# A change to a kernel

A Trainium2 kernel in raw Bass. Each change is traced through the code before it is run; then its result is given, and at the end why.

## The inputs

From the reference program:

~~~python
D_MODEL = 1024
BATCH = 1
SEQ = 512
DEPTH = 1
GDN_HEADS = 8
GDN_HEAD_DIM = 128
GDN_WIDTH = GDN_HEADS * GDN_HEAD_DIM
GDN_CONV = 4
GDN_CHUNK = 64
SC_WIDTH = D_MODEL
SC_CONV = 3
N_EXPERTS = 32
TOP_K = 4
D_FF = D_MODEL
SWIGLU_LIMIT = 7.0
SWIGLU_ALPHA = 1.702
MOE_BLOCK = 128
NORM_EPS = 1e-6
IN_SPLITS = (3 * GDN_WIDTH, GDN_WIDTH, GDN_HEADS, GDN_HEADS, SC_WIDTH, SC_WIDTH, SC_WIDTH, D_MODEL, D_MODEL)
D_IN = 4 * GDN_WIDTH + 2 * GDN_HEADS + 3 * SC_WIDTH + 2 * D_MODEL
kernel_name = 'hybrid_gdn_shortconv_moe_block'
_drawn_inputs = setup_inputs
def setup_inputs(seed: int = 0) -> dict:
    key = jax.random.key(seed)
    ks = jax.random.split(key, 20)
    f32 = jnp.float32
    L = DEPTH
    def nrm(k, shape, fan_in):
        return jax.random.normal(k, shape, f32) * (fan_in ** -0.5)
    def gain(k, shape):
        return 1.0 + 0.02 * jax.random.normal(k, shape, f32)
    def small(k, shape):
        return 0.01 * jax.random.normal(k, shape, f32)
    dt = jnp.exp(jax.random.uniform(ks[6], (L, GDN_HEADS), f32, math.log(1e-3), math.log(1e-1)))
    return {
        'x': jax.random.normal(ks[0], (BATCH, SEQ, D_MODEL), f32),
        'norm_mix_g': gain(ks[1], (L, D_MODEL)),
        'w_in': nrm(ks[2], (L, D_MODEL, D_IN), D_MODEL),
        'gdn_conv_w': nrm(ks[3], (L, GDN_CONV, 3 * GDN_WIDTH), GDN_CONV),
        'gdn_A_log': jnp.log(jax.random.uniform(ks[4], (L, GDN_HEADS), f32, 1.0, 16.0)),
        'gdn_dt_bias': dt + jnp.log(-jnp.expm1(-dt)),
        'gdn_norm_g': gain(ks[5], (L, GDN_HEAD_DIM)),
        'w_o_gdn': nrm(ks[7], (L, GDN_WIDTH, D_MODEL), GDN_WIDTH),
        'sconv_w': nrm(ks[8], (L, SC_CONV, SC_WIDTH), SC_CONV),
        'w_o_sconv': nrm(ks[9], (L, SC_WIDTH, D_MODEL), SC_WIDTH),
        'w_mix_out': nrm(ks[10], (L, D_MODEL, D_MODEL), D_MODEL),
        'norm_ffn_g': gain(ks[11], (L, D_MODEL)),
        'w_router': nrm(ks[12], (L, D_MODEL, N_EXPERTS), D_MODEL),
        'b_router': small(ks[13], (L, N_EXPERTS)),
        'w_gate_up': nrm(ks[14], (L, N_EXPERTS, D_MODEL, 2 * D_FF), D_MODEL),
        'b_gate_up': small(ks[15], (L, N_EXPERTS, 2 * D_FF)),
        'w_down': nrm(ks[16], (L, N_EXPERTS, D_FF, D_MODEL), D_FF),
        'b_down': small(ks[17], (L, N_EXPERTS, D_MODEL)),
        'norm_final_g': gain(ks[18], (D_MODEL,)),
    }
def setup_inputs(seed=0):
    import zlib
    import numpy as np
    out = dict(_drawn_inputs(seed))
    spreads = {}
    factors = {'b_gate_up': 8.0, 'b_down': 8.0, 'norm_final_g': 2.911}
    for name, (base, spread) in spreads.items():
        noise = np.random.default_rng([zlib.crc32(name.encode()), seed]).standard_normal(out[name].shape)
        drawn = base * np.exp(spread * noise) if base else spread * noise
        out[name] = __import__('jax').numpy.asarray(drawn.astype(out[name].dtype))
    for name, factor in factors.items():
        out[name] = (out[name] * factor).astype(out[name].dtype)
    return out
~~~

## The kernel

This version passes the check below. Parts that the changes do not touch are left out, as marked.

~~~python
import math
from contextlib import ExitStack
import concourse.bass as bass
from concourse import mybir
ALU = mybir.AluOpType
ACT = mybir.ActivationFunctionType
AX = mybir.AxisListType.X
F32 = mybir.dt.float32
F32R = mybir.dt.float32r
I32 = mybir.dt.int32
U32 = mybir.dt.uint32
P = 128
# ... lines 13 to 18 left out
def hybrid_block(nc, x, norm_mix_g, w_in, gdn_conv_w, gdn_A_log, gdn_dt_bias, gdn_norm_g, w_o_gdn,
                 sconv_w, w_o_sconv, w_mix_out, norm_ffn_g, w_router, b_router, w_gate_up,
                 b_gate_up, w_down, b_down, norm_final_g, out):
    _, SEQ, D = x.shape
    TT = SEQ // P
    KD = D // P
    HEADS = gdn_A_log.shape[1]
    QKV = gdn_conv_w.shape[2] // P
    CONV = gdn_conv_w.shape[1]
    SCONV = sconv_w.shape[1]
    E = w_router.shape[2]
    TOPK = 4
    EPS = 1e-6
    GW = 512
    GT = GW // P
# ... lines 34 to 45 left out
    xn2_d = nc.dram_tensor("xn2_scratch", (SEQ, D), F32, kind="Internal").ap()
# ... lines 47 to 53 left out
    with ExitStack() as ctx:
        def sem(name):
            return ctx.enter_context(nc.semaphore(name))
# ... lines 57 to 60 left out
        def keep(name, shape, dt=F32):
            return ctx.enter_context(nc.sbuf_tensor(name, shape, dt))
        ident = keep("ident", [P, P])
        tri = keep("tri", [P, P])
        strict = keep("strict", [P, P])
# ... lines 66 to 84 left out
        def mix_sb(name, shape, dt=F32):
            return mixer.enter_context(nc.sbuf_tensor(name, shape, dt))
# ... lines 87 to 91 left out
        def front_sb(name, shape, dt=F32):
            return front.enter_context(nc.sbuf_tensor(name, shape, dt))
# ... lines 94 to 97 left out
        LAST = TT - 1
# ... lines 99 to 104 left out
        arena.enter_context(nc.sbuf_tensor("arena", [P, ARENA // 4], F32))
# ... lines 106 to 270 left out
        with nc.Block() as block:
            @block.sync
            def _(sp):
# ... lines 274 to 290 left out
                for first, part in ((A0, 0), (B0, 32)):
                    sp.dma_start(wab_raw[:, :, part:part + HEADS],
                                 w_in_k[:, :, first:first + HEADS]).then_inc(s_ab_raw, 16)
# ... lines 294 to 358 left out
            def _(pool):
# ... lines 360 to 388 left out
                for g in (Z_0, Z_1):
                    for kq in range(2):
# ... lines 391 to 393 left out
                        nc.gpsimd.tensor_tensor(lo[:, kq, :, :], raw[:, kq, :, :], hi[:, kq, :, :].bitcast(F32),
                                                ALU.subtract).then_inc(z_l, 1)
# ... lines 396 to 415 left out
                pool.wait_ge(s_kraw, 2 * LAST)
# ... lines 417 to 433 left out
            def _(act):
# ... lines 435 to 445 left out
                def turned(tiles):
                    for k in tiles:
                        act.wait_ge(s_xT, k + 1)
                        nc.scalar.activation(xT_hi[:, k, :], PS[:, k, :], ACT.Copy, scale=mix_gain(k)).then_inc(s_xh, 1)
                def split(g, parts=range(2)):
                    for kq in parts:
                        act.wait_ge(s_raw[kq], 16 * (g + 1))
                        wait(act, s_grp if kq else s_used, g)
                        nc.scalar.activation(hi[:, kq, :, :], raw[:, kq, :, :], ACT.Copy).then_inc(s_h, 1)
# ... lines 455 to 458 left out
                nc.scalar.activation(wab_hi[:], wab_raw[:], ACT.Copy).then_inc(s_abh, 1)
# ... lines 460 to 473 left out
                nc.scalar.activation(ab[:, :], PS[:, 0, :], ACT.Copy).then_inc(s_ab, 1)
# ... lines 475 to 488 left out
                def by_token(c):
                    act.wait_ge(s_yout, 16)
                    for g in BOTH:
                        nc.scalar.activation(half(kd[:, c], g), PB[:, bank_of_k(c) + g], ACT.Copy).then_inc(s_kraw, 1)
# ... lines 493 to 516 left out
                def split_second(g, banks_done):
                    act.wait_ge(s_raw[1], 16 * (g + 1))
                    act.wait_ge(banks_done, GT)
                    nc.scalar.activation(hi[:, 1, :, :], raw[:, 1, :, :], ACT.Copy).then_inc(s_h, 1)
# ... lines 521 to 574 left out
                def copy_F(c):
                    for g in BOTH:
# ... lines 577 to 579 left out
                        nc.scalar.activation(half(F, g), PB[:, BANK_A + g], ACT.Copy).then_inc(s_copied, 1)
                def copy_FT(c):
                    for g in BOTH:
                        act.wait_ge(s_products, product_number(c, F_TURNED, g) + 1)
                        nc.scalar.activation(half(FT, g), PB[:, BANK_C + g], ACT.Copy).then_inc(s_copied, 1)
                def copy_F2T(c):
                    for g in BOTH:
# ... lines 587 to 589 left out
                        nc.scalar.activation(half(F2T, g)[HALF:], PB[HALF:, BANK_A + g, :, 0:HALF], ACT.Copy).then_inc(s_copied, 1)
# ... lines 591 to 617 left out
                for c in CHUNKS:
# ... lines 619 to 621 left out
                    for g in BOTH:
                        act.wait_ge(s_vn, 2 * c + g + 1)
                        nc.scalar.activation(half(vnew, g), PB[:, BANK_D + g], ACT.Copy).then_inc(s_vnew, 1)
# ... lines 625 to 634 left out
            def _(dve):
                steps = [0]
                def link(ins):
                    steps[0] = steps[0] + 1
                    ins.then_inc(s_v, 1)
                    dve.wait_ge(s_v, steps[0])
# ... lines 641 to 655 left out
                def turned(tiles):
                    for k in tiles:
                        dve.wait_ge(s_xh, k + 1)
                        nc.vector.scalar_tensor_tensor(out=xT_lo[:, k, :], in0=PS[:, k, :], scalar=mix_gain(k),
                                                       in1=xT_hi[:, k, :].bitcast(F32), op0=ALU.mult,
                                                       op1=ALU.subtract).then_inc(s_xl, 1)
                def split(g, parts=range(2)):
                    for kq in parts:
                        dve.wait_ge(s_h, 2 * g + kq + 1)
                        nc.vector.tensor_tensor(lo[:, kq, :, :], raw[:, kq, :, :], hi[:, kq, :, :].bitcast(F32),
                                                ALU.subtract).then_inc(s_l, 1)
# ... lines 667 to 671 left out
                nc.vector.tensor_tensor(wab_lo[:], wab_raw[:], wab_hi[:].bitcast(F32), ALU.subtract).then_inc(s_abl, 1)
# ... lines 673 to 706 left out
                def conv_tile(n, j):
# ... lines 708 to 710 left out
                    first = steps[0] + (CONV - 2) * tile
                    for d in range(1, CONV):
                        if d > 1:
                            dve.wait_ge(s_v, first + d - 1)
                        ins = nc.vector.scalar_tensor_tensor(
# ... lines 716 to 758 left out
                nc.vector.tensor_tensor(ekd, PB[:, 1, 0, TH:2 * TH], gc, ALU.subtract).then_inc(s_gc, 1)
# ... lines 760 to 853 left out
                for c in CHUNKS:
                    if c >= 1:
                        for g in BOTH:
# ... lines 857 to 861 left out
                            nc.vector.tensor_tensor(half(r, g), half(vb, g), half(r, g), ALU.subtract).then_inc(s_r, 1)
# ... lines 863 to 904 left out
            def _(pe):
# ... lines 906 to 915 left out
                def group(g, s, between=()):
                    first = isinstance(g, int) and g == 0
# ... lines 918 to 1037 left out
                pe.wait_ge(s_kraw, 2 * LAST)
# ... lines 1039 to 1130 left out
                for c in CHUNKS:
# ... lines 1132 to 1161 left out
                    for g in BOTH:
                        pe.wait_ge(s_vnew, 2 * c + g + 1)
                        if c == 0:
                            pe.wait_ge(s_sqq, 2 * LAST + g + 1)
# ... lines 1166 to 1173 left out
        PM = ctx.enter_context(nc.psum_tensor("PM", [P, 8, GW], F32))
        def slab(name, offset, shape, dt=F32):
            return nc.alloc_sbuf_tensor_at(name, shape, dt, offset=slab_base + offset)
        ITEMS = E * TT
        CH = 12
        RAW = 6
        SPL = 4
# ... lines 1181 to 1202 left out
        xgT_hi = slab("xgT_hi", 144 * KB, [P, KD, P], F32R)
        xgT_lo = slab("xgT_lo", 148 * KB, [P, KD, P], F32R)
# ... lines 1205 to 1221 left out
        xg = slab("xg", 172 * KB, [P, D])
# ... lines 1223 to 1237 left out
        ones = small_sb("ones", [P, P])
        index = small_sb("index", [P, ITEMS + 4], U32)
# ... lines 1240 to 1253 left out
        taken = tri[:].rearrange("p (t e) -> p t e", t=TT)
        place = off_blocks[:].rearrange("p (t e) -> p t e", t=TT)
# ... lines 1256 to 1275 left out
        s_hT, s_hTc = sem("s_h_turned"), sem("s_h_turned_copied")
# ... lines 1277 to 1283 left out
        s_io, s_iota, s_pk, s_on1 = sem("s_iotas"), sem("s_iotas_as_floats"), sem("s_pick_ready"), sem("s_ones_ready")
        s_vr = sem("s_routing_step")
        s_taken, s_place, s_first, s_hot, s_idx = (sem("s_taken_ready"), sem("s_places"), sem("s_first_one_hots"),
# ... lines 1287 to 1289 left out
        e_h, e_l, e_used = sem("s_weights_hi"), sem("s_weights_lo"), sem("s_weights_used")
# ... lines 1291 to 1293 left out
        def chunk_number(i, m):
            return FIRST + CH * i + m
# ... lines 1296 to 1301 left out
        def load_gate_up(sp, e, k, m):
            one = gu[bass.ds(e, 1), k].rearrange("a p c -> (a p) c")
            sp.dma_start(mraw[:, raw_slot(m), :], one).then_inc(s_mraw[raw_slot(m)], 16)
        def load_down(sp, e, k, m):
            one = dn[bass.ds(e, 1), k].rearrange("a p kk c -> (a p) kk c")
            sp.dma_start(mraw[:, raw_slot(m), :].rearrange("p (kk c) -> p kk c", kk=2), one
                         ).then_inc(s_mraw[raw_slot(m)], 16)
        def weights_hi(act, i, m):
            act.wait_ge(s_mraw[raw_slot(m)], 16 * loads_of_slot(i, m))
            act.wait_ge(e_used, chunk_number(i, m) + 1)
            nc.scalar.activation(mhi[split_slot(m)][:], mraw[:, raw_slot(m), :], ACT.Copy).then_inc(e_h, 1)
        def weights_lo(dve, i, m):
            dve.wait_ge(e_h, chunk_number(i, m) + 1)
            nc.vector.tensor_tensor(mlo[split_slot(m)][:], mraw[:, raw_slot(m), :],
                                    mhi[split_slot(m)][:].bitcast(F32), ALU.subtract).then_inc(e_l, 1)
        TURN_HIDDEN_AFTER = 2
        INDEX_AFTER = 3
# ... lines 1319 to 1324 stand in the diff
        s_th, s_hh, s_hl = sem("s_hidden_turned"), sem("s_hidden_hi"), sem("s_hidden_lo")
        s_y, s_yst, s_goal = sem("s_y_rows"), sem("s_y_stored"), sem("s_target_copied")
        s_yfree, s_idle = sem("s_y_rows_free"), sem("s_idle_step")
# ... lines 1328 to 1336 left out
        gate_up_bank = PM[:, 0:4, :]
        y_bank = PM[:, 4:6, :]
        turn_bank = PM[:, 6:8, :].rearrange("p b c -> p (b c)").rearrange("p (k s) -> p k s", s=P)
        index_bank = PM[:, 5, 0:ITEMS]
# ... lines 1341 to 1348 stand in the diff
        assert len(rows_t) == TT
        BANK_OF_TILE = (0, 2, 6, 4)
        y_by_token = y_d.rearrange("(t p k) d -> t p (k d)", p=P, k=TOPK)
# ... lines 1352 to 1355 left out
        with nc.Block() as block:
            @block.sync
            def _(sp):
# ... lines 1359 to 1397 left out
                for t in range(TT):
                    sp.wait_ge(s_xn2, t + 1)
                    sp.dma_start(xn2_d.rearrange("(t p) d -> p t d", p=P)[:, t, :], xn2[:, t, :]).then_inc(s_store, 16)
                last = last_item(sp)
                with sp.Fori(0, last) as i:
                    for m in range(CH):
                        sp.wait_ge(e_l, chunk_number(i, m) - RAW + 1)
# ... lines 1405 to 1408 left out
                for m in range(4):
                    sp.wait_ge(e_l, chunk_number(last, m) - RAW + 1)
# ... lines 1411 to 1413 left out
                for t in range(TT):
                    if t == 0:
                        sp.wait_ge(e_l, chunk_number(last, 0))
                    elif t < TT - 1:
                        sp.wait_ge(e_l, chunk_number(last, 2 * t - 1) + 1)
                    else:
                        sp.wait_ge(e_used, chunk_number(last, 3) + 1 + SPL)
# ... lines 1421 to 1429 left out
            def _(pool):
                nc.gpsimd.memset(zeros[:], 0.0).then_inc(s_zeros, 1)
                nc.gpsimd.memset(ones[:], 1.0).then_inc(s_on1, 1)
                nc.gpsimd.memset(index[:], 0).then_inc(s_on1, 1)
                nc.gpsimd.memset(ones_row[:], 1.0).then_inc(s_on1, 1)
# ... lines 1435 to 1449 left out
                nc.gpsimd.iota(iota_i[:, P:P + TT], [[0, TT]], base=SEQ * TOPK, channel_multiplier=1).then_inc(s_io, 1)
                nc.gpsimd.iota(iota_i[:, P + TT:], [[TOPK * P, TT], [1, TOPK]], base=0, channel_multiplier=TOPK).then_inc(s_io, 1)
                nc.gpsimd.iota(iota_t[:], [[1, SEQ]], base=0, channel_multiplier=0).then_inc(s_io, 1)
# ... lines 1453 to 1466 left out
                nc.gpsimd.memset(xg[:], 0.0).then_inc(s_clear, 1)
                pool.wait_ge(s_clear, 2 + TT)
                last = last_item(pool)
                pool.wait_ge(s_idle, 1)
                pool.sem_inc(s_yfree, 1)
                def step(n=0):
# ... lines 1473 to 1479 stand in the diff
                def hidden(i):
                    pool.wait_ge(s_prod, i + 1)
                    pool.wait_ge(s_sig, i + 1)
                    nc.gpsimd.tensor_tensor(hid, up, sig, ALU.mult).then_inc(s_hid, 1)
                def scatter(i):
                    nc.gpsimd.tensor_copy(now[:, 1:2], target[:, bass.ds(i, 1)]).then_inc(s_goal, 1)
# ... lines 1486 to 1488 left out
                    nc.gpsimd.indirect_dma_start(y_d, bass.IndirectOffsetOnAxis(ap=now[:, 1:2], axis=0), y_rows[:], None,
                                                 bounds_check=SEQ * TOPK - 1, oob_is_err=False).then_inc(s_yst, 16)
                    pool.wait_ge(s_yst, 16 * i + 16)
# ... lines 1492 to 1498 stand in the diff
                nc.gpsimd.tensor_tensor(mixing[:], chosen[:], weight[:].unsqueeze(2).to_broadcast([P, K4, E]),
                                        ALU.mult).then_inc(s_mixw, 1)
                pool.wait_ge(s_mixw, 1)
# ... lines 1502 to 1507 left out
                nc.gpsimd.tensor_copy(goal[:, 0:1], target[:, bass.ds(last, 1)]).then_inc(s_goalf, 1)
                nc.gpsimd.tensor_copy(goal_f[:, 0:1], index[:, bass.ds(last, 1)]).then_inc(s_goalf, 1)
# ... lines 1510 to 1512 left out
                nc.gpsimd.indirect_dma_start(goal_f[:, 1:2], None, w_d, bass.IndirectOffsetOnAxis(ap=goal[:, 0:1], axis=0),
                                             bounds_check=SEQ * TOPK - 1, oob_is_err=False).then_inc(s_ws, 16)
# ... lines 1515 to 1517 left out
                pool.wait_ge(s_ws, 16)
                nc.gpsimd.tensor_scalar(put_back[:], iota_tok[:], goal_f[:, 0:1], goal_f[:, 1:2],
# ... lines 1520 to 1526 stand in the diff
                    scatter(i)
                pool.sem_inc(s_stored, 1)
                pool.wait_ge(s_xg, 16 * last + 16)
# ... lines 1530 to 1537 left out
            def _(act):
                def split(g):
                    for kq in range(2):
                        act.wait_ge(t_raw[kq], 16 * (g + 1))
                        wait(act, t_grp if kq else t_used, g)
                        nc.scalar.activation(hi3[kq][:], raw3[:, kq, :, :], ACT.Copy).then_inc(t_h, 1)
                split(0)
                for g in range(N3):
                    if g + 1 < N3:
                        split(g + 1)
                    if g == GATES + 1:
                        for k in range(KD):
                            nc.scalar.activation(out_hi[:, k, :], zT[:, k, :], ACT.Copy).then_inc(s_oh, 1)
# ... lines 1551 to 1556 left out
                    if g == YA - 1:
                        act.wait_ge(s_yin, 16)
                        for k in range(KD):
                            nc.scalar.activation(xT_hi[:, k, :], ybT[:, k, :], ACT.Copy).then_inc(s_yh, 1)
                    if YB <= g < MIX:
                        for j in range(GT):
                            k = GT * (g - YB) + j
                            act.wait_ge(s_merge, k + 1)
                            nc.scalar.activation(out_hi[:, k, :], gateA[:, k, :], ACT.Copy).then_inc(s_mh, 1)
                act.wait_ge(s_zeros, 1)
                act.sem_inc(e_used, SPL)
# ... lines 1568 to 1570 left out
                nc.scalar.activation(b_out[:], b_raw[:], ACT.Copy).then_inc(s_b3h, 1)
                act.wait_ge(s_br, 32)
                act.wait_ge(s_merge, KD)
                nc.scalar.activation(bias[0:2 * E, :], bias_raw[:], ACT.Copy).then_inc(s_bh, 1)
                def pick_expert(i):
                    nc.scalar.activation(expert[:], ones_row[:], ACT.Copy, scale=pick[:, bass.ds(i, 1)]).then_inc(s_exp2, 1)
                act.wait_ge(s_pk, 4)
                act.wait_ge(s_on1, 3)
# ... lines 1579 to 1581 left out
                weights_hi(act, -1, 5)
# ... lines 1583 to 1587 left out
                def turned(t):
                    act.wait_ge(s_hT, t + 1)
                    for q in range(2):
                        nc.scalar.activation(hTurned[:, GT * q:GT * (q + 1), t * P:(t + 1) * P],
                                             PM[:, 2 * (t % 2) + q, :].rearrange("p (k s) -> p k s", s=P),
                                             ACT.Copy).then_inc(s_hTc, 1)
                for t in range(TT):
                    squares(t)
                    turned(t)
# ... lines 1597 to 1604 stand in the diff
                    nc.scalar.activation(sig, gate, ACT.Sigmoid, scale=ALPHA).then_inc(s_sig, 1)
                def hidden_hi(i):
                    act.wait_ge(s_th, i + 1)
                    nc.scalar.activation(hT_hi[:], turn_bank, ACT.Copy).then_inc(s_hh, 1)
                def y_copy(i):
# ... lines 1610 to 1628 stand in the diff
                    for m in range(2, 6):
                        weights_hi(act, i, m)
                    hidden_hi(i)
                    for m in range(6, 12):
                        weights_hi(act, i, m)
                    sigmoid(i + 1)
                    tokens_hi(i + 2)
                    act.wait_ge(e_used, chunk_number(i, 0) + 1 + SPL)
                    pick_expert(i + 2)
                    weights_hi(act, i, 12)
                    weights_hi(act, i, 13)
                    y_copy(i)
                act.wait_ge(s_mixT, 1)
                nc.scalar.activation(mix_wT[:], PM[0:3 * E, 3, :].rearrange("p (t s) -> p t s", t=TT), ACT.Copy).then_inc(s_mixc, 1)
                hidden_hi(last)
                weights_hi(act, last, 2)
                weights_hi(act, last, 3)
                act.wait_ge(e_used, chunk_number(last, 3) + 1 + SPL)
                act.wait_ge(s_yfree, last + 1)
                for n in range(2):
                    nc.scalar.activation(y_rows[:, n * GW:(n + 1) * GW], y_bank[:, n, :], ACT.Copy).then_inc(s_ylast, 1)
# ... lines 1650 to 1655 left out
            def _(dve):
                steps = [0]
                def link(ins):
                    steps[0] += 1
                    ins.then_inc(s_vr, 1)
                    dve.wait_ge(s_vr, steps[0])
# ... lines 1662 to 1668 left out
                def choose(t):
                    picks = slice(t * TOPK, (t + 1) * TOPK)
                    dve.wait_ge(s_logit, t + 1)
                    dve.wait_ge(s_rstd3, t + 1)
                    link(nc.vector.scalar_tensor_tensor(out=logits[:, t, :], in0=logit_bank(t),
                                                        scalar=stat3[:, 2, t:t + 1], in1=router_b, op0=ALU.mult,
                                                        op1=ALU.add))
                    link(nc.vector.max(top[:, t, :], logits[:, t, :]))
                    link(nc.vector.max_index(top_i[:, t, :], top[:, t, :], logits[:, t, :]))
                    link(nc.vector.tensor_copy(e_f[:, picks], top_i[:, t, 0:TOPK]))
                    link(nc.vector.tensor_tensor(chosen[:, picks, :], iota[:, 0:E].unsqueeze(1).to_broadcast([P, TOPK, E]),
                                                 e_f[:, picks].unsqueeze(2).to_broadcast([P, TOPK, E]), ALU.is_equal))
# ... lines 1681 to 1686 stand in the diff
                    for kq in range(2):
                        dve.wait_ge(t_h, 2 * g + kq + 1)
                        nc.vector.tensor_tensor(lo3[kq][:], raw3[:, kq, :, :], hi3[kq][:].bitcast(F32),
                                                ALU.subtract).then_inc(t_l, 1)
                def add_tile(g, j):
                    rows = h_rows[:, j, GW * (g - MIX):GW * (g - MIX + 1)]
                    nc.vector.tensor_tensor(rows, rows, PM[:, GT * (g % 2) + j, :], ALU.add).then_inc(s_hrow, 1)
                split(0)
                for g in range(MIX):
                    split(g + 1)
                    if g == GATES + 1:
                        for k in range(KD):
                            dve.wait_ge(s_oh, k + 1)
                            nc.vector.tensor_tensor(out_lo[:, k, :], zT[:, k, :], out_hi[:, k, :].bitcast(F32),
                                                    ALU.subtract).then_inc(s_ol, 1)
                    if g == YA - 1:
                        for k in range(KD):
                            dve.wait_ge(s_yh, k + 1)
                            nc.vector.tensor_tensor(xT_lo[:, k, :], ybT[:, k, :], xT_hi[:, k, :].bitcast(F32),
                                                    ALU.subtract).then_inc(s_yl, 1)
                    if YA <= g:
                        dve.wait_ge(t_grp, g + 1)
                    for j in range(GT):
# ... lines 1710 to 1715 left out
                        elif YB <= g:
# ... lines 1717 to 1723 left out
                            nc.vector.tensor_tensor(out_lo[:, k, :], gateA[:, k, :], out_hi[:, k, :].bitcast(F32),
                                                    ALU.subtract).then_inc(s_ml, 1)
# ... lines 1726 to 1731 left out
                nc.vector.tensor_tensor(b_out[E:2 * E, :], b_raw[E:2 * E, :], b_out[E:2 * E, :].bitcast(F32),
                                        ALU.subtract).then_inc(s_b3l, 1)
                dve.wait_ge(s_bh, 1)
                nc.vector.tensor_tensor(bias[E:2 * E, :], bias_raw[E:2 * E, :], bias[E:2 * E, :].bitcast(F32),
                                        ALU.subtract).then_inc(s_bl, 1)
# ... lines 1737 to 1740 left out
                weights_lo(dve, -1, 4)
                weights_lo(dve, -1, 5)
# ... lines 1743 to 1749 left out
                complete(2)
                second_norm(1)
                choose(0)
# ... lines 1753 to 1768 stand in the diff
                link(nc.vector.tensor_tensor(over, most.to_broadcast([P, TT - 1]), limits, ALU.is_gt))
                link(nc.vector.tensor_reduce(more[:, 7:8], over, AX, ALU.add))
                nc.vector.tensor_copy(more_items[:, 0:1], more[:, 7:8]).then_inc(s_more, 1)
# ... lines 1772 to 1777 stand in the diff
                link(nc.vector.tensor_reduce(pos, at_place[:], AX, ALU.add))
                link(nc.vector.tensor_scalar(blk, pos, float(P), None, ALU.is_ge))
                link(nc.vector.scalar_tensor_tensor(out=blk2, in0=pos, scalar=2.0 * P, in1=blk, op0=ALU.is_ge, op1=ALU.add))
                link(nc.vector.scalar_tensor_tensor(out=blk3, in0=pos, scalar=3.0 * P, in1=blk2, op0=ALU.is_ge, op1=ALU.add))
                link(nc.vector.scalar_tensor_tensor(out=item, in0=blk3, scalar=float(E), in1=e_f, op0=ALU.mult, op1=ALU.add))
                link(nc.vector.scalar_tensor_tensor(out=within, in0=blk3, scalar=-float(P), in1=pos, op0=ALU.mult, op1=ALU.add))
# ... lines 1784 to 1806 stand in the diff
                link(nc.vector.reciprocal(sums[:, TT:2 * TT], sums[:, 0:TT]))
                nc.vector.tensor_tensor(by_tile(weight[:]), by_tile(ex4),
                                        sums[:, TT:2 * TT].unsqueeze(2).to_broadcast([P, TT, TOPK]), ALU.mult
                                        ).then_inc(s_weight, 1)
                def clamp(i, first=False):
                    dve.wait_ge(e_used, chunk_number(i - 1, 11 if first else 7) + 1 + SPL)
                    if not first:
# ... lines 1814 to 1822 left out
                def hidden_lo(i):
                    dve.wait_ge(s_hh, i + 1)
                    nc.vector.tensor_tensor(hT_lo[:], turn_bank, hT_hi[:].bitcast(F32), ALU.subtract).then_inc(s_hl, 1)
# ... lines 1826 to 1830 left out
                nc.vector.tensor_tensor(mix3[:, :, 2 * E:], mix_w[:], mix3[:, :, 0:E].bitcast(F32),
                                        ALU.subtract).then_inc(s_mix3, 1)
                tokens_lo(1)
                gated(0)
                last = last_item(dve)
# ... lines 1836 to 1859 left out
                def add_products(t):
# ... lines 1861 to 1863 left out
                    nc.vector.tensor_tensor(h, PM[:, BANK_OF_TILE[t]:BANK_OF_TILE[t] + 2, :], h, ALU.add).then_inc(s_sum, 1)
# ... lines 1865 to 1878 left out
            def _(pe):
                def turn_row_tile(t):
                    pe.wait_ge(s_hrow, TT + t + 1)
                    wait(pe, s_hTc, 2 * (t - 1))
# ... lines 1883 to 1886 left out
                def router(t):
                    pe.wait_ge(s_rw, 1)
                    pe.wait_ge(s_hTc, 2 * (t + 1))
                    wait(pe, s_taken, t - 1)
                    for k in range(KD):
                        mm = pe.matmul(logit_bank(t), hTurned[:, k, t * P:(t + 1) * P], router_w[:, k, :],
                                       start=(k == 0), stop=(k == KD - 1))
                    mm.then_inc(s_logit, 1)
# ... lines 1895 to 1942 left out
                turn_row_tile(1)
                router(0)
                mix_tile(1, 3).then_inc(s_tile3, 1)
# ... lines 1946 to 1967 stand in the diff
                        mm = pe.matmul(index_bank, slot_is[:, n, :], item_is[:, n, :], start=(n == 0), stop=(n == K4 - 1))
                    mm.then_inc(s_idx, 1)
                def turn_tokens(i):
                    pe.wait_ge(s_xg, 16 * i)
                    for k in range(KD):
                        mm = pe.transpose(turn_bank[:, k, :], xg[:, k * P:(k + 1) * P], ident[:, :])
                    mm.then_inc(s_tx, 1)
                def turn_hidden(i):
                    pe.wait_ge(s_hid, i + 1)
                    for k in range(KD):
                        mm = pe.transpose(turn_bank[:, k, :], hid[:, k * P:(k + 1) * P], ident[:, :])
                    mm.then_inc(s_th, 1)
                def gate_up(i, m0, first=False):
# ... lines 1981 to 1989 stand in the diff
                            pe.matmul(gate_up_bank[:, n, :], xgT_hi[:, k, :], w_hi[:, n, :], start=False, stop=False)
                            pe.matmul(gate_up_bank[:, n, :], xgT_hi[:, k, :], w_lo[:, n, :], start=False, stop=False)
                        for n in range(4):
                            mm = pe.matmul(gate_up_bank[:, n, :], xgT_lo[:, k, :], w_hi[:, n, :], start=False, stop=(k == KD - 1))
                        mm.then_inc(e_used, 1)
                        if m0 == 0 and k == TURN_HIDDEN_AFTER:
                            turn_hidden(i - 1)
                        if first and k == INDEX_AFTER:
                            index_products()
                def down(i, m0, between=None):
                    pe.wait_ge(s_hl, i + 1)
                    pe.wait_ge(s_y, i + 1)
                    for d in range(4):
                        m = m0 + d
                        pe.wait_ge(e_l, chunk_number(i, m) + 1)
# ... lines 2005 to 2010 left out
                            for n in range(2):
                                mm = pe.matmul(y_bank[:, n, :], hT_lo[:, k, :], w_hi[:, kk, n, :], start=False, stop=(k == KD - 1))
# ... lines 2013 to 2028 stand in the diff
                gate_up(0, 4, first=True)
                turn_tokens(1)
                last = last_item(pe)
                with pe.Fori(0, last) as i:
                    pe.wait_ge(s_gate, i + 1)
# ... lines 2034 to 2040 stand in the diff
                for t in range(TT):
                    mm = pe.transpose(PM[0:3 * E, 3, t * P:(t + 1) * P], mix3[:, t, :].bitcast(F32), ident[:, :])
                mm.then_inc(s_mixT, 1)
                turn_hidden(last)
                def bias_product(t):
                    for n in range(2):
                        pe.matmul(PM[:, BANK_OF_TILE[t] + n, :], mix_wT[:, t, :], b_out[:, n * GW:(n + 1) * GW],
                                  start=True, stop=False)
                def last_rows(t):
                    for n in range(2):
                        pe.wait_ge(s_ylast, n + 1)
                        pe.matmul(PM[:, BANK_OF_TILE[t] + n, :], put_back[:, t * P:(t + 1) * P],
# ... lines 2053 to 2090 left out
~~~

## The check

Each version is built for the chip and then run in the instruction-level simulator with its race detector on. The run must end, and the outputs must be finite and agree with the reference within bounds. A version can fail by a data race, a semaphore race, a deadlock, NaN or inf, wrong values, a read of memory that it has not written, or a refusal by the build. The simulator fills memory that was never written with NaN and refuses most reads of bytes that still belong to an earlier tile.

## Change 1, to the kernel above

~~~diff
--- before.py
+++ after.py
@@ -1319,6 +1319,8 @@
         LIMIT, ALPHA = 7.0, 1.702
         s_now, s_xg, s_tx = sem("s_index_copied"), sem("s_tokens_gathered"), sem("s_tokens_turned")
         s_gh, s_gl = sem("s_tokens_hi"), sem("s_tokens_lo")
+        s_first_tx, s_first_gh, s_first_gl = (sem("s_first_tokens_turned"), sem("s_first_tokens_hi"),
+                                              sem("s_first_tokens_lo"))
         s_exp2 = sem("s_expert_picked")
         s_gate, s_up, s_sig, s_prod, s_hid = (sem("s_gate_clamped"), sem("s_up_clamped"), sem("s_gate_sigmoid"),
                                               sem("s_gate_times_up"), sem("s_hidden"))
@@ -1341,8 +1343,8 @@
         def logit_bank(t):
             return PM[:, 4 + t % 2, t * E:(t + 1) * E]
         def place_bank(t):
-            return PM[:, t // LAST, t * E:(t + 1) * E]
-        count_bank = PM[:, 1, TT * E:(TT + 1) * E]
+            return PM[:, t, t * E:(t + 1) * E]
+        count_bank = PM[:, LAST, TT * E:(TT + 1) * E]
         rows_t = [mraw[:, 2 * n:2 * n + 2, :].rearrange("p s c -> p (s c)").rearrange("p (k d) -> p k d", k=TOPK)
                   for n in range(RAW // 2)]
         rows_t.append(slab("rows3", 48 * KB, [P, TOPK, D])[:])
@@ -1473,7 +1475,7 @@
                     nc.gpsimd.tensor_tensor(idle[:, n:n + 1], idle[:, 1:2], idle[:, 1:2], ALU.add).then_inc(s_idle, 1)
                 def gather(i):
                     nc.gpsimd.tensor_copy(now[:, 0:1], index[:, bass.ds(i, 1)]).then_inc(s_now, 1)
-                    pool.wait_ge(s_now, i)
+                    pool.wait_ge(s_now, i - 1)
                     step()
                     nc.gpsimd.indirect_dma_start(xg[:], None, xn2_d, bass.IndirectOffsetOnAxis(ap=now[:, 0:1], axis=0),
                                                  bounds_check=SEQ - 1, oob_is_err=False).then_inc(s_xg, 16)
@@ -1492,7 +1494,8 @@
                     pool.sem_inc(s_yfree, 1)
                 pool.wait_ge(s_store, 16 * TT)
                 pool.wait_ge(s_index, 1)
-                gather(1)
+                nc.gpsimd.indirect_dma_start(xg[:], None, xn2_d, bass.IndirectOffsetOnAxis(ap=index[:, 1:2], axis=0),
+                                             bounds_check=SEQ - 1, oob_is_err=False).then_inc(s_xg, 16)
                 pool.wait_ge(s_weight, 1)
                 nc.gpsimd.dma_start(w_d.rearrange("(t p k) c -> p t (k c)", p=P, k=TOPK),
                                     weight[:].rearrange("p (t k) -> p t k", t=TT)).then_inc(s_wout, 16)
@@ -1520,7 +1523,7 @@
                                         ALU.is_equal, ALU.mult).then_inc(s_put, 1)
                 pool.wait_ge(s_ycl, 16 * TT)
                 with pool.Fori(0, last) as i:
-                    pool.wait_ge(s_tx, i + 2)
+                    pool.wait_ge(s_tx, i + 1)
                     gather(i + 2)
                     pool.wait_ge(s_th, i + 1)
                     hidden(i + 1)
@@ -1597,8 +1600,13 @@
                 act.wait_ge(s_tile3, TT)
                 weights_hi(act, -1, 6)
                 weights_hi(act, -1, 7)
+                def first_tokens_hi():
+                    for q in range(2):
+                        ks = slice(GT * q, GT * (q + 1))
+                        act.wait_ge(s_first_tx, q + 1)
+                        nc.scalar.activation(xgT_hi[:, ks, :], turn_bank[:, ks, :], ACT.Copy).then_inc(s_first_gh, 1)
                 def tokens_hi(i):
-                    act.wait_ge(s_tx, i + 1)
+                    act.wait_ge(s_tx, i)
                     nc.scalar.activation(xgT_hi[:], turn_bank, ACT.Copy).then_inc(s_gh, 1)
                 def sigmoid(i):
                     act.wait_ge(s_gate, i + 1)
@@ -1610,19 +1618,18 @@
                     act.wait_ge(e_used, chunk_number(i, 11) + 1 + SPL)
                     act.wait_ge(s_yfree, i + 1)
                     nc.scalar.activation(y_rows[:].rearrange("p (b c) -> p b c", b=2), y_bank, ACT.Copy).then_inc(s_y, 1)
-                tokens_hi(0)
-                for m in range(8, 10):
-                    weights_hi(act, -1, m)
+                first_tokens_hi()
                 act.wait_ge(s_d4, 1)
                 nc.scalar.activation(ex4, d4, ACT.Exp).then_inc(s_ex4, 1)
+                weights_hi(act, -1, 8)
+                pick_expert(1)
+                weights_hi(act, -1, 9)
                 for m in range(10, 14):
                     weights_hi(act, -1, m)
                 act.wait_ge(s_mixw, TOPK)
                 for n in range(2):
                     nc.scalar.activation(mix3[:, :, n * E:(n + 1) * E], mix_w[:], ACT.Copy).then_inc(s_mix3, 1)
                 tokens_hi(1)
-                act.wait_ge(e_used, chunk_number(-1, 4) + 1 + SPL)
-                pick_expert(1)
                 sigmoid(0)
                 last = last_item(act)
                 with act.Fori(0, last) as i:
@@ -1681,6 +1688,9 @@
                     nc.vector.tensor_reduce(taken[:, t, :], chosen[:, picks, :].rearrange("p k e -> p e k"), AX,
                                             ALU.add).then_inc(s_taken, 1)
                 def first_one_hot(t):
+                    dve.wait_ge(s_taken, t + 1)
+                    dve.wait_ge(s_place, t + 1)
+                    link(nc.vector.tensor_copy(place[:, t, :], place_bank(t)))
                     nc.vector.tensor_scalar(first_is[:, t, :], iota[:, 0:P], place[:, t, 0:1], taken[:, t, 0:1],
                                             ALU.is_equal, ALU.mult).then_inc(s_first, 1)
                 def split(g):
@@ -1753,16 +1763,12 @@
                 complete(3)
                 second_norm(2)
                 choose(1)
+                first_one_hot(0)
                 second_norm(3)
                 choose(2)
+                first_one_hot(1)
                 choose(3)
-                dve.wait_ge(s_taken, TT)
-                dve.wait_ge(s_place, 3)
-                link(nc.vector.tensor_copy(place[:, 0:3, :], PM[:, 0, 0:3 * E].rearrange("p (t e) -> p t e", t=3)))
-                for t in range(3):
-                    first_one_hot(t)
-                dve.wait_ge(s_place, 4)
-                link(nc.vector.tensor_copy(place[:, LAST, :], place_bank(LAST)))
+                first_one_hot(2)
                 first_one_hot(3)
                 dve.wait_ge(s_clear, 1 + TT)
                 link(nc.vector.tensor_reduce(most, count_bank, AX, ALU.max))
@@ -1772,6 +1778,15 @@
                 nc.vector.tensor_tensor(by_tile(d4), top[:, :, 0:TOPK], top[:, :, 0:1].to_broadcast([P, TT, TOPK]),
                                         ALU.subtract).then_inc(s_d4, 1)
                 weights_lo(dve, -1, 6)
+                def tokens_lo(i):
+                    dve.wait_ge(s_gh, i)
+                    nc.vector.tensor_tensor(xgT_lo[:], turn_bank, xgT_hi[:].bitcast(F32), ALU.subtract).then_inc(s_gl, 1)
+                for q in range(2):
+                    ks = slice(GT * q, GT * (q + 1))
+                    dve.wait_ge(s_first_gh, q + 1)
+                    nc.vector.tensor_tensor(xgT_lo[:, ks, :], turn_bank[:, ks, :], xgT_hi[:, ks, :].bitcast(F32),
+                                            ALU.subtract).then_inc(s_first_gl, 1)
+                weights_lo(dve, -1, 7)
                 link(nc.vector.tensor_tensor(at_place[:].rearrange("p (t k) e -> p t k e", t=TT),
                                              chosen[:].rearrange("p (t k) e -> p t k e", t=TT),
                                              place.unsqueeze(2).to_broadcast([P, TT, TOPK, E]), ALU.mult))
@@ -1784,23 +1799,18 @@
                 link(nc.vector.scalar_tensor_tensor(out=row, in0=within, scalar=-1.0, in1=iota[:, P + TT:P + TT + K4],
                                                     op0=ALU.mult, op1=ALU.add))
                 link(nc.vector.tensor_scalar(tok4, row, -float(SEQ * TOPK), None, ALU.add))
-                def tokens_lo(i):
-                    dve.wait_ge(s_gh, i + 1)
-                    nc.vector.tensor_tensor(xgT_lo[:], turn_bank, xgT_hi[:].bitcast(F32), ALU.subtract).then_inc(s_gl, 1)
-                tokens_lo(0)
-                weights_lo(dve, -1, 7)
                 for n in range(K4):
                     nc.vector.tensor_scalar(slot_is[:, n, :], iota[:, 0:P], within[:, n:n + 1], None,
                                             ALU.is_equal).then_inc(s_hot, 1)
                     nc.vector.tensor_scalar(item_is[:, n, :], iota[:, 0:P], item[:, n:n + 1], tok4[:, n:n + 1],
                                             ALU.is_equal, ALU.mult).then_inc(s_hot, 1)
                 weights_lo(dve, -1, 8)
-                weights_lo(dve, -1, 9)
                 dve.wait_ge(s_idx, 1)
                 dve.wait_ge(s_on1, 3)
                 link(nc.vector.tensor_scalar(target_f[:, :], index_bank, iota[:, P:P + 1], None, ALU.add))
                 link(nc.vector.tensor_copy(target[:], target_f[:, :]))
                 nc.vector.tensor_scalar(index[:, 0:ITEMS], target[:], 2, None, ALU.logical_shift_right).then_inc(s_index, 1)
+                weights_lo(dve, -1, 9)
                 weights_lo(dve, -1, 10)
                 dve.wait_ge(s_ex4, 1)
                 link(nc.vector.tensor_reduce(sums[:, 0:TT], by_tile(ex4), AX, ALU.add))
@@ -1946,22 +1956,29 @@
                 turn_row_tile(2)
                 router(1)
                 turn_row_tile(3)
-                router(2)
-                router(3)
-                def places_from(t):
+                def places(t):
+                    pe.wait_ge(s_on1, 3)
+                    pe.wait_ge(s_hTc, 2 * (LAST if t < 2 else TT))
                     pe.wait_ge(s_taken, t + 1)
-                    pe.matmul(place_bank(t), strict[:, :], taken[:, t, :], start=(t == 0), stop=(t == LAST - 1))
-                    for later in range(t + 1, TT):
-                        pe.matmul(place_bank(later), ones[:, :], taken[:, t, :], start=(t == 0 and later == LAST), stop=False)
-                    mm = pe.matmul(count_bank, ones[:, :], taken[:, t, :], start=False, stop=(t == TT - 1))
-                    mm.then_inc(s_place, 1)
+                    if t < LAST:
+                        for b in range(t):
+                            pe.matmul(place_bank(t), ones[:, :], taken[:, b, :], start=(b == 0), stop=False)
+                        pe.matmul(place_bank(t), strict[:, :], taken[:, t, :], start=(t == 0), stop=True).then_inc(s_place, 1)
+                    if t == LAST - 1:
+                        for b in range(LAST):
+                            pe.matmul(place_bank(LAST), ones[:, :], taken[:, b, :], start=(b == 0), stop=False)
+                            pe.matmul(count_bank, ones[:, :], taken[:, b, :], start=False, stop=False)
+                    if t == LAST:
+                        pe.matmul(place_bank(t), strict[:, :], taken[:, t, :], start=False, stop=False)
+                        pe.matmul(count_bank, ones[:, :], taken[:, t, :], start=False, stop=True).then_inc(s_place, 1)
                 def first_tokens(t):
                     pe.wait_ge(s_first, t + 1)
                     pe.wait_ge(s_xn2, t + 1)
                     for k in range(KD):
                         mm = pe.matmul(turn_bank[:, k, :], xn2[:, t, k * P:(k + 1) * P], first_is[:, t, :],
                                        start=(t == 0 and k % GT == 0), stop=(t == TT - 1 and k % GT == GT - 1))
-                    return mm
+                        if t == LAST and k % GT == GT - 1:
+                            mm.then_inc(s_first_tx, 1)
                 def index_products():
                     for n in range(K4):
                         pe.wait_ge(s_hot, 2 * n + 2)
@@ -1981,9 +1998,12 @@
                     pe.wait_ge(s_exp2, i + 1)
                     for n in range(4):
                         pe.matmul(gate_up_bank[:, n, :], expert[:, :], bias[:, n * GW:(n + 1) * GW], start=True, stop=False)
-                    pe.wait_ge(s_gl, i + 1)
+                    if not first:
+                        pe.wait_ge(s_gl, i)
                     for k in range(KD):
                         m = m0 + k
+                        if first and k % GT == 0:
+                            pe.wait_ge(s_first_gl, k // GT + 1)
                         pe.wait_ge(e_l, chunk_number(i - 1, m) + 1)
                         w_hi, w_lo = (w[split_slot(m)][:].rearrange("p (n c) -> p n c", n=4) for w in (mhi, mlo))
                         for n in range(4):
@@ -2013,16 +2033,16 @@
                         mm.then_inc(e_used, 1)
                         if d == 0 and between is not None:
                             turn_tokens(between)
-                pe.wait_ge(s_on1, 3)
-                pe.wait_ge(s_hTc, 2 * TT)
-                places_from(0)
-                places_from(1)
-                places_from(2)
+                places(0)
+                router(2)
                 first_tokens(0)
-                places_from(3)
-                for t in range(1, TT):
-                    mm = first_tokens(t)
-                mm.then_inc(s_tx, 1)
+                places(1)
+                router(3)
+                first_tokens(1)
+                places(2)
+                places(3)
+                first_tokens(2)
+                first_tokens(3)
                 pe.wait_ge(s_bl, 1)
                 pe.wait_ge(s_pk, 4)
                 pe.wait_ge(s_more, 1)
@@ -2034,7 +2054,7 @@
                     pe.wait_ge(s_up, i + 1)
                     gate_up(i + 1, 0)
                     down(i, 8, between=i + 2)
-                pe.wait_ge(s_gl, last + 2)
+                pe.wait_ge(s_gl, last + 1)
                 pe.wait_ge(s_gate, last + 1)
                 pe.wait_ge(s_up, last + 1)
                 pe.wait_ge(s_mix3, 3)
~~~

### Trace

1. The diff, hunk by hunk:
 - Three new semaphores: `s_first_tx`, `s_first_gh`, `s_first_gl`.
 - `place_bank(t)` moves from banks 0/1 to bank t; `count_bank` moves from bank 1 to bank 3, columns 128:160.
 - Pool `gather` waits for `s_now` at i-1. The first gather reads `index[:, 1:2]` directly. The loop waits for `s_tx` at i+1.
 - ACT: `first_tokens_hi` by halves, `tokens_hi` threshold i, `pick_expert(1)` moved between chunks 8 and 9, exponent earlier.
 - DVE: `first_one_hot` copies its own place tile and is interleaved with `choose`. `tokens_lo` has threshold i, the first lo split is by halves, and `weights_lo` 7 and 9 move.
 - PE: `places(t)` replaces `places_from`. `first_tokens` increments per half, `gate_up` waits per half, the routing order is new, and the final `s_gl` wait is last+1.

2. Do the places sum correctly? t=0: strict·taken0 with start=True. t=1: ones·taken0 with start, then strict·taken1. t=2: ones·taken0, ones·taken1, strict·taken2. In `places(2)`, `place_bank(3)` takes ones·taken0 with start=True and clears bank 3's bits. Count's first product then finds clear bits and overwrites columns 128:160. Products b=1,2 accumulate in both. `places(3)` adds strict·taken3 and ones·taken3 with start=False. Each is the right sum, and bank 3 has a single start, which suits the bank-wide clearing stated in the Trainium skill's PSUM page. Columns end at 160, inside 512.

3. Are banks 0..3 free by then? ACT's `turned(t)` reads banks 2*(t%2)+q: tiles 0 and 2 use 0,1, and tiles 1 and 3 use 2,3. `places(0)` and `places(1)` write banks 0 and 1 after `s_hTc` 6, so tile 2 has been copied. `places(2)` writes banks 2 and 3 after `s_hTc` 8, so tile 3 has been copied. `turn_row_tile(3)` is earlier on PE. That closes.

4. Does DVE read a bank that PE is writing? `s_place` 1,2,3 sit on the last product of banks 0,1,2; PE then moves to banks 3, 4/5 or 6/7. `s_place` 4 is on the final count product, after which bank 3 is quiet. `most` is read after `first_one_hot(3)`. `gate_up(0)` writes banks 0..3 only after `s_more`, which follows the linked reads. No collision.

5. Logits: router(2) reuses bank 4 after `s_taken` 1, so choose(0) has read it. Router(3) reuses bank 5 after `s_taken` 2. Both hold in the new order.

6. Can first_tokens(0) start too early on banks 6,7? It waits for `s_first` 1, and DVE reaches that after `complete(3)`, `second_norm(2)` and `choose(1)`, so mixer tiles there have been added. Between first_tokens(0) and (1) PE touches banks 1 and 5 only. Starts occur at t=0, k=0 and k=4, one per bank, so the interleaving leaves the sums intact.

7. Is there a cycle? DVE `first_one_hot(0)` needs `s_place` 1; PE `places(0)` needs taken 1 and `s_hTc` 6, both earlier. PE first_tokens(0) needs choose(1), fed by router(1), earlier. DVE choose(2) needs router(2), placed before first_tokens(0). `first_one_hot(1)` needs places(1), which needs taken 2. choose(3) needs router(3), before first_tokens(1). places(2) needs taken 3, places(3) needs taken 4; choose(3) precedes `first_one_hot(2)` on DVE. Each wait points backwards.

8. `s_on1` reaches 3 from `ones`, `index` and `ones_row`, so waiting for 3 covers all of these memsets. `taken` and `place` are complete before their readers: the copy is linked before the pointer-scalar read.

9. First tokens: at t=3, k=3 gives `s_first_tx` 1 with bank 6 final; k=7 gives 2 with bank 7 final. ACT reads bank 6 while PE writes bank 7, then DVE reads bank 6 while ACT reads bank 7. PE k=0..3 waits for `s_first_gl` 1 and reads half 0 only; k=4 waits for 2. `turn_tokens(1)` follows k=4's wait, so bank reads are finished.

10. Renumbering: `turn_tokens(1)` makes `s_tx` 1 and tokens_hi(1) waits for 1; that increment also follows every `gate_up(0)` read of xgT. tokens_lo(1) waits for `s_gh` 1 and makes `s_gl` 1; gate_up(1) waits for 1. Middle trip i=5: gather(7) waits for `s_tx` 6, meaning `turn_tokens(6)` has read xg; tokens_hi(7) waits for 7, made by turn_tokens(7). Last trip i=last-1 runs tokens through last+1, so the final `s_gl` wait of last+1 is reachable and exact.

11. Gathers: gather(2) makes `s_now` 1 and waits for 1. Gathers 1..last+1 make `s_xg` 16*(last+1), matching the final wait. gather(3) rewrites `now[:, 0:1]` only after `s_tx` 2, which needed `s_xg` 32. The direct gather follows `s_index` 1 and the `s_clear` wait; its offsets are a U32 column. Nothing writes `index` afterwards in printed lines.

12. Does `pick_expert(1)` lose its `e_used` wait? The removed threshold was chunk_number(-1,4)+1+4. `weights_hi(-1, 8)` just ahead waits for chunk_number(-1,8)+1, the same number. Gate-up chunk 4 follows the bias products that read `expert`, so the overwrite is ordered.

13. Chunk progress: PE consumes m=4 after `s_first_gl` 1. DVE has done lo 6, halves, 7, the one-hots, then 8, which needs ACT's 8, needing one used chunk. `s_idx` needs m=7 (k=3), available. lo 9 follows the index; PE needs it only at k=5, after index_products. hi 9 needs two used chunks. `s_d4` precedes lo 6, so ACT's exponent is not stuck. Chunks remain ascending.

14. The allocations of `first_is` and `at_place` and the total semaphore count are in left-out lines; an alias with xgT_lo or a semaphore limit cannot be judged from what is printed.

15. The riskiest new access is the PE write to banks 2 and 3 in `places(2)`, closed by `pe.wait_ge(s_hTc, 2 * (LAST if t < 2 else TT))`. Next is the early rewrite of `expert`, closed by the `e_used` wait in `weights_hi(-1, 8)`. No fault follows from the printed lines, so the forecast is that the version passes.

Verdict before the run: it passes the check (chance of passing: 88 in 100).

### Result

The version passed the check. It also gave the right result on a Trainium2 chip.

## Why change 1 passed

A near version failed with a data race:

~~~text
PsumBankConflict: PSUM bank conflict (core 0): PE WRITE(PM) and the earlier Activation READ(PM) both use PSUM bank 0, partitions 0-31, and nothing orders them: the earlier instruction is Activation instruction #332 and engine PE is only synchronized with Activation instructions through #330.
Prior Instruction I-4396 : ACT Activation wait:S[s_h_turned]>=3 out=[dt.float32@h_turned_3764_set+256:[[4096, 128], [512, 4], [1, 128]]] in=[dt.float32@PM_set:[[4096, 128], [1, 512]], 0, 1, 0] func=ActivationFunctionType.Copy  update:S[s_h_turned_copied]++1
[cut]
~~~

From that version to this one:

~~~diff
--- before.py
+++ after.py
@@ -1959,5 +1959,5 @@
                 def places(t):
                     pe.wait_ge(s_on1, 3)
-                    pe.wait_ge(s_hTc, 2 * min(t, LAST - 1) + 4)
+                    pe.wait_ge(s_hTc, 2 * (LAST if t < 2 else TT))
                     pe.wait_ge(s_taken, t + 1)
                     if t < LAST:
~~~

The tightest place is bank 0 in `places(0)`. `place_bank(t)` is now bank t, while ACT's `turned(t)` reads banks `2 * (t % 2) + q`, so tiles 0 and 2 pass through banks 0 and 1. Tile 2's two copies bring `s_hTc` to 5 and 6. `pe.wait_ge(s_hTc, 2 * (LAST if t < 2 else TT))` asks for 6, 6, 8, 8. The near version's `2 * min(t, LAST - 1) + 4` gives 4, 6, 8, 8, so only t=0 differs.

At 4 PE knows only of tiles 0 and 1. The message shows the unordered read: `S[s_h_turned]>=3` is tile 2 and `+256` is its token offset with q=0, hence bank 0. PE's order reached Activation #330, and the read is #332. The PE write is the strict product of `places(0)`: only the wait for t=0 differs between the versions, and that product is the one write to bank 0 that `places(0)` makes. `router(2)`, which waits for `2 * (t + 1)` = 6, now comes after `places(0)` and cannot help. The earlier kernel waited `pe.wait_ge(s_hTc, 2 * TT)` before every places product.

The deciding rule, in the message and the Trainium skill's page "PSUM — Partial Sum Buffer", is that two engines' accesses to one bank and quadrant must be ordered. The near version on a chip: not run.

The trace in hindsight. The forecast was right. Step 3 decided it: it matched tiles 0 and 2 to banks 0,1, tiles 1 and 3 to banks 2,3, and found the thresholds 6 and 8.

Step 4 is false in "PE then moves to banks 3, 4/5 or 6/7": after `s_place` 1 PE uses bank 4, then 6/7, then bank 1; after `s_place` 2 it uses bank 5, then 6/7, then banks 2 and 3. Each place bank is still left alone until its copy, except bank 3, which is read only after `s_place` 4.

Step 6 rested on the left-out `complete` for "mixer tiles there have been added". Step 14 left aliasing and the semaphore count open; the pass and the chip result settle both for this program.

To carry over. When PSUM tiles are moved to other banks and one full wait is replaced by per-tile thresholds, list for each bank the last read by another engine and check that the threshold before the first new write covers that read's increment.
